# A change to a kernel

A Trainium2 kernel in raw Bass. Each change is traced through the code before it is run; then its result is given, and at the end why.

## The inputs

From the reference program:

~~~python
D_MODEL = 1024
BATCH = 1
SEQ = 256
DEPTH = 1
D_MIX = D_MODEL
ATTN_WIDTH = D_MIX // 2
CONV_WIDTH = D_MIX - ATTN_WIDTH
N_HEADS = 8
HEAD_DIM = ATTN_WIDTH // N_HEADS
CONV_KERNEL = 31
MOBA_BLOCK = 256
MOBA_TOPK = 3
Q_CHUNK = 64
ROPE_THETA = 10000.0
D_FF = -(-8 * D_MODEL // (3 * 256)) * 256
EPS = 1e-6
D_IN = 3 * ATTN_WIDTH + 2 * CONV_WIDTH
DEPTH_2 = 2
CHUNK = 64
Q_BLOCK = 128
N_MIXERS = 2
N_HEADS_2 = 16
HEAD_DIM_2 = 64
D_ATT = N_HEADS_2 * HEAD_DIM_2
SSM_GROUP = 16
D_SSM = D_MODEL
N_GROUPS = D_SSM // SSM_GROUP
STATE = 64
_FF_RAW = -(-8 * D_MODEL // 3)
D_FF_2 = -(-_FF_RAW // 256) * 256
N_FOX = (DEPTH_2 + 1) // 2
N_S5 = DEPTH_2 // 2
DT_MIN = 1e-3
DT_MAX = 1e-1
_drawn_inputs = setup_inputs
def setup_inputs(seed=0):
    out = dict(first_inputs(seed))
    for name, value in second_inputs(seed + 1).items():
        if name != "x":
            out[name + "_2"] = value
    return out
def setup_inputs(seed=0):
    import zlib
    import numpy as np
    out = dict(_drawn_inputs(seed))
    spreads = {}
    factors = {'norm1_g': 3.243,
     'glu_b': 3.31,
     'q_norm_g': 8.0,
     'k_norm_g': 8.0,
     'conv_ln_g': 3.288,
     'conv_ln_b': 3.356,
     'norm2_g': 2.704,
     'fox_q_gain_2': 4.9,
     'fox_k_gain_2': 4.862,
     's5_lam_re_2': 200.0,
     'mix_post_gain_2': 12.055,
     'ffn_pre_gain_2': 7.476,
     'ffn_post_gain_2': 42.208,
     's5_log_dt_2': 54.784,
     's5_lam_im_2': 50.032,
     's5_b_re_2': 64.0,
     's5_b_im_2': 64.0,
     's5_c_re_2': 64.0,
     's5_c_im_2': 64.0}
    for name, (base, spread) in spreads.items():
        noise = np.random.default_rng([zlib.crc32(name.encode()), seed]).standard_normal(out[name].shape)
        drawn = base * np.exp(spread * noise) if base else spread * noise
        out[name] = jnp.asarray(drawn.astype(out[name].dtype))
    for name, factor in factors.items():
        out[name] = (out[name] * factor).astype(out[name].dtype)
    return out
~~~

## The kernel

This version passes the check below. Parts that the changes do not touch are left out, as marked.

~~~python
import math
from contextlib import ExitStack
import numpy as np
import concourse.bass as bass
from concourse import mybir
F32 = mybir.dt.float32
F32R = mybir.dt.float32r
BF16 = mybir.dt.bfloat16
ACT = mybir.ActivationFunctionType
ALU = mybir.AluOpType
AX = mybir.AxisListType
P = 128
TOK = 256
RT = TOK // P
D = 1024
KT = D // P
DFF = 2816
FT = DFF // P
FP = FT // 2
EPS = 1e-6
HD = 64
H1 = 8
H2 = 16
# ... lines 24 to 29 stand in the diff
SC = 16
T = 8
NCH = TOK // T
GB = 4
NBLK = NG // GB
UNIT = 2048
RAW = 4
RING = 2
NEG = -3.0e38
NORMS = ("n1", "q", "k", "ln", "f1", "fp", "blk0", "blk1", "blk2", "blk3", "pm0", "f2", "pf0", "s", "pm1", "f3", "pf1")
NORM_COUNTS = {st: 1 if st in ("q", "k", "ln") or st[:3] == "blk" else RT for st in NORMS}
class Program:
    def __init__(self, nc, ctx, io):
        self.nc, self.ctx, self.io = nc, ctx, io
# ... lines 44 to 46 left out
    KINDS = {
# ... lines 48 to 52 left out
        "head_sums": (("q", "k", "ln", "blk0", "blk1", "blk2", "blk3"), 1),
# ... lines 54 to 60 left out
        "probs": (("a1", "a2"), {"a1": 2 * H1, "a2": 2 * H2}), "max": (("a1", "a2"), {"a1": 2 * H1, "a2": 2 * H2}),
        "scores": (("a1", "a2"), {"a1": H1, "a2": H2}), "turned": (("a1", "a2"), {"a1": H1, "a2": H2}),
        "pt": (("a1", "a2"), {"a1": H1, "a2": H2}), "out": (("a1", "a2"), {"a1": H1, "a2": H2}),
        "heads_in": (("a1", "a2"), {"a1": H1, "a2": H2}), "heads_out": (("a1", "a2"), {"a1": H1, "a2": H2}),
# ... lines 65 to 74 left out
    def sem(self, name):
        shared, _ = self.resolve(name)
        if shared not in self.sems:
            self.sems[shared] = self.ctx.enter_context(self.nc.semaphore(shared))
        return self.sems[shared]
    def past(self, name, value):
        return self.sem(name), self.resolve(name)[1] + value
    def plan_units(self):
# ... lines 83 to 108 left out
        feature_pairs("u", w_in, 3 * AW, 4)
        half_k("q", w_in, 0, 1)
        half_k("k", w_in, AW, 1)
        half_k("v", w_in, 2 * AW, 1)
# ... lines 113 to 115 left out
        for name, c0 in (("fox", D), ("q0", 0), ("v0", 2 * D), ("k1", D + 512), ("q1", 512), ("v1", 2 * D + 512),
# ... lines 117 to 121 left out
        feature_pairs("glu", io["s5_w_glu_2"][0], 0, 4)
        k_pairs("o3", io["s5_w_out_2"][0], 4)
        ffn("f3", io["ffn_w_gate_2"][1], io["ffn_w_up_2"][1], io["ffn_w_down_2"][1])
    def place(self):
# ... lines 126 to 139 left out
        self.actH = fixed("actH", [P, KT, TOK], F32R)
        self.actL = fixed("actL", [P, KT, TOK], F32R)
# ... lines 142 to 145 left out
        self.ident = fixed("ident", [P, P], F32)
        self.ones = fixed("ones", [P, P], F32)
# ... lines 148 to 151 left out
        self.vectors = fixed("vectors", [P, VCOLS + TAPS * 4], F32)
        self.vec, self.taps = self.vectors[:, 0:VCOLS], self.vectors[:, VCOLS:]
# ... lines 154 to 156 left out
        self.ss = fixed("ss", [P, 16], F32)
# ... lines 158 to 163 left out
        self.nmax, self.rsum, self.rinv = (fixed(n, [P, RT, H2], F32) for n in ("nmax", "rsum", "rinv"))
# ... lines 165 to 178 left out
        pen = Pen(P0, W0)
# ... lines 180 to 184 left out
        pen = Pen(W0)
# ... lines 186 to 190 left out
        pen = Pen(W0)
# ... lines 192 to 194 left out
        self.atmp, self.atmp2 = pen("atmp", [P, NG, 4]), pen("atmp2", [P, NG, 4])
        pen = Pen(self.where["postgain0"], self.where["postgain0"] + 8192)
        self.lamdt = pen("s5_lamdt", [P, 3, NG])
        self.small = {n: self.lamdt[:, i] for i, n in enumerate(("LR", "LI", "ldt"))}
        self.small |= {n: pen("s5_" + n, [P, NG]) for n in
                      ("dt lr th k t thr ab sh tt lrc lrb eb r1 r2 den rden em ar ai nre zr zi "
                       "m1").split()}
        pen = Pen(R0, P0)
        self.hpad = pen("hpad", [P, 4, TAPS - 1 + TOK])
        self.cacc = pen("cacc", [P, 4, TOK])
        self.csig = pen("csig", [P, 4, TOK])
        self.qn, self.kn = pen("qn", [P, RT, AW]), pen("kn", [P, RT, AW])
        self.vn = pen("vn", [P, RT, AW])
        self.qt, self.kt1 = pen("qt1", [HD, H1, TOK]), pen("kt1", [HD, H1, TOK])
# ... lines 209 to 215 stand in the diff
        self.rope = at("rope", [P, RT, 2, HD], F32, self.where["pt1"] + 2048)
        self.diag = at("diag", [P, 2 * P], F32, self.where["p1"])
        self.rtmp = at("rtmp", [P, AW], F32, self.where["p1"])
        self.rtmp2 = at("rtmp2", [P, AW], F32, self.where["pt1"])
        pen = Pen(R0, P0)
        self.gH, self.gL = pen("gH", [P, FT, TOK], F32R), pen("gL", [P, FT, TOK], F32R)
        self.sg = pen("sg", [P, 2 * TOK])
        self.prod = pen("prod", [P, 2 * TOK])
        pen = Pen(R0)
        AUG = HD + 2
        self.qa, self.ka = pen("qa", [P, RT, H2, AUG]), pen("ka", [P, RT, H2, AUG])
        self.va = pen("va", [P, RT, D])
        self.ga = pen("ga", [P, RT, D])
        self.qt2, self.kt2 = pen("qt2", [AUG, H2, TOK]), pen("kt2", [AUG, H2, TOK])
# ... lines 230 to 235 left out
        self.fT = at("fT", [H2, TOK], F32, self.where["p2"])
        pen = Pen(R0)
# ... lines 238 to 246 left out
        self.sgT, self.yoT = (at(n, [P, KT, TOK], F32, R0 + 8192 * i) for i, n in enumerate(("sgT", "yoT")))
        self.yoH, self.yoL = (at(n, [P, KT, TOK], F32R, R0 + 8192 * i) for i, n in ((2, "yoH"), (3, "yoL")))
        self.ygT = at("ygT", [P, KT, TOK], F32, self.where["Uall"])
# ... lines 250 to 256 left out
        self.ps = ctx.enter_context(nc.psum_tensor("ps", [P, 8, 512], F32))
# ... lines 258 to 270 left out
    def split_high(self, act, n0, it=0):
# ... lines 272 to 275 left out
        act.activation(self.whi[:, n0 % RING, :], self.wraw[:, n0 % RAW, :], ACT.Copy).then_inc(self.hi_done, 1)
# ... lines 277 to 281 left out
    def mm_features(self, pe, n0, bank, it=0, ready=None, order=range(KT)):
        pe.wait_ge(self.lo_done, n0 + 4 * it + 1)
        s = n0 % RING
        for f in range(2):
            out = self.ps[:, bank, f * TOK:(f + 1) * TOK]
# ... lines 287 to 314 left out
    def mm_k_pair(self, pe, n0, base, xh, xl, k0, kn, waits=(), step=1, first=None):
# ... lines 316 to 319 left out
        for k, r in order:
# ... lines 321 to 323 left out
            h, l = xh[:, k0 + k, r * P:(r + 1) * P], xl[:, k0 + k, r * P:(r + 1) * P]
            w = [[t[:, s, k * 1024 + c * 512:k * 1024 + (c + 1) * 512] for c in range(2)]
                 for t in (self.whi, self.wlo)]
            st, sp_ = k0 + k == 0, k0 + k == kn - 1
# ... lines 328 to 336 left out
    def tp_spot(self, kt, banks):
        b, h = banks[kt % len(banks)], kt // len(banks)
        return self.ps[:, b, h * TOK:(h + 1) * TOK]
    def keep_warm(self, pe, bank, count=WARM):
        for _ in range(count):
            pe.matmul(self.ps[:, bank, :].rearrange("p (a b) -> p a b", a=4), self.identb[:],
                      self.identb[:].unsqueeze(1).to_broadcast([P, 4, P]), start=True, stop=True)
    def pe_turn(self, pe, st, banks, n=KT, scaled=True):
        def one(kt, r):
# ... lines 346 to 349 left out
            return pe.transpose(out, self.nat[:, r, cols], self.ident[:])
# ... lines 351 to 363 left out
    def act_turn(self, act, st, banks, n=KT, gain=None):
        for kt in range(n):
            act.wait_ge(*self.past(st + "_transposed", kt + 1))
            g = 1.0 if gain is None else self.vec[:, gain + kt:gain + kt + 1]
            act.activation(self.actH[:, kt, :], self.tp_spot(kt, banks), ACT.Copy, scale=g)\
               .then_inc(self.sem(st + "_high_ready"), 1)
    def dve_turn(self, dve, st, banks, n=KT, gain=None):
        for kt in range(n):
# ... lines 372 to 375 left out
            else:
                i = dve.scalar_tensor_tensor(self.actL[:, kt, :], self.tp_spot(kt, banks),
                                             self.vec[:, gain + kt:gain + kt + 1], hi, ALU.mult, ALU.subtract)
            i.then_inc(self.sem(st + "_act_ready"), 1)
    def act_squares(self, act, st, src, r, *ready):
        act.wait_ge(*ready)
        act.activation(self.nat[:, r, :], src, ACT.Square, accum_out=self.ss[:, r:r + 1])\
# ... lines 383 to 390 left out
    def pool_rstd(self, pool, st, mean_of, ready, cols=None):
        for i, c in enumerate((slice(0, 1), slice(1, 2)) if cols is None else (slice(0, cols),)):
            rs = self.rs[:, c]
            pool.wait_ge(*self.past(ready, i + 1))
            pool.tensor_scalar(rs, self.ss[:, c], 1.0 / mean_of, EPS, ALU.mult, ALU.add)\
                .then_inc(self.sem(st + "_var"), 1)
            pool.wait_ge(*self.past(st + "_var", i + 1))
            pool.tensor_tensor(rs, rs, self.mhalf[:, c], ALU.pow).then_inc(self.sem(st + "_rstd"), 1)
    def dve_scale(self, dve, st):
        for r in range(RT):
            dve.wait_ge(*self.past(st + "_rstd", r + 1))
            dve.tensor_scalar(self.rdiag[:, r, :], self.ident[:], self.rs[:, r:r + 1], None, ALU.mult)\
# ... lines 403 to 405 left out
    def dve_postnorm(self, dve, st, base, gain, gain_ready, gain_value):
        dve.wait_ge(*self.past(gain_ready, gain_value))
        g = gain[:].rearrange("p (a b) -> p a b", a=2)
        for r in range(RT):
# ... lines 410 to 414 left out
            dve.scalar_tensor_tensor(self.x[:, r, :], self.nat[:, r, :], self.rs[:, r:r + 1], self.x[:, r, :],
                                     ALU.mult, ALU.add).then_inc(self.sem(st + "_x_ready"), 1)
# ... lines 417 to 426 left out
    def act_pair(self, act, st, n0, a, f0, it=0, f_step=0):
# ... lines 428 to 436 left out
        act.activation(dst, self.prod[:].rearrange("p (a b) -> p a b", a=2), ACT.Copy)\
# ... lines 438 to 495 left out
    def pool_prep(self, pool, b0, it=0, step=0):
# ... lines 497 to 504 left out
        def times(out, f, w, n):
            return pool.tensor_tensor(out, f[:, g, :].unsqueeze(3).to_broadcast([P, GB, n, SC]),
                                      w[:, g, :].unsqueeze(2).to_broadcast([P, GB, n, SC]), ALU.mult)
# ... lines 508 to 513 left out
        pool.tensor_tensor(r, r, t[:, :, 0:T, :], ALU.add).then_inc(done, 1)
# ... lines 515 to 518 left out
        pool.tensor_tensor(o, o, t[:], ALU.add).then_inc(done, 1)
    def pe_prep(self, pe, a, b0, it=0, step=0):
# ... lines 521 to 526 left out
        for i in range(GB):
            last = pe.transpose(self.ps[:, a + 2, i * P:(i + 1) * P],
                                self.rtb[:, s, i, :, :].rearrange("p t c -> p (t c)"), self.ident[:])
# ... lines 530 to 535 left out
    def act_prep(self, act, a, b0, it=0, step=0):
# ... lines 537 to 541 left out
        act.activation(self.rsb[:, s], self.ps[:, a + 2, :].rearrange("p (i c) -> p i c", i=GB), ACT.Copy)\
           .then_inc(self.sem("prep_rout"), 1)
        act.wait_ge(*self.past("prep_kmul", b + 1))
        act.activation(self.ksb[:, s, P:2 * P], self.ps[:, a + 3, 0:P], ACT.Copy)\
# ... lines 546 to 554 left out
    def pe_attention(self, pe, st, heads, qt, kt, v, p, pt, sb, tb, o_at, between=None):
# ... lines 556 to 567 left out
        def turn(h):
# ... lines 569 to 571 left out
            for i in range(3):
                last = pe.transpose(self.ps[:, tb[h % 2], i * P:(i + 1) * P], p[:, h % 2, i * P:(i + 1) * P],
                                    self.ident[:])
# ... lines 575 to 596 left out
    def act_attention(self, act, st, h, p, rsum, nmax, sb):
# ... lines 598 to 600 left out
        for r in range(RT):
            c0, nk = (0, P) if r == 0 else (P, 2 * P)
            act.activation(p[:, h % 2, c0:c0 + nk], self.ps[:, sb[h % 2], c0:c0 + nk], ACT.Exp,
                           bias=nmax[:, r, h:h + 1], accum_out=rsum[:, r, h:h + 1])\
               .then_inc(self.sem(st + "_probs"), 1)
    def dve_attention(self, dve, st, heads, pt, nmax, sb, tb, between=None):
        h0, h1 = heads
        for h in range(h0, h1 + 1):
            if h < h1:
                dve.wait_ge(*self.past(st + "_scores", h + 1))
                for r in range(RT):
                    c0, nk = (0, P) if r == 0 else (P, 2 * P)
                    dve.reduce_max(nmax[:, r, h:h + 1], self.ps[:, sb[h % 2], c0:c0 + nk], AX.X, negate=True)\
                       .then_inc(self.sem(st + "_max"), 1)
            if h > h0:
                g = h - 1
                dve.wait_ge(*self.past(st + "_turned", g + 1))
                if g >= 2:
                    dve.wait_ge(*self.past(st + "_out", g - 1))
                dve.tensor_copy(pt[:, g % 2, :], self.ps[:, tb[g % 2], 0:384]).then_inc(self.sem(st + "_pt"), 1)
            if between:
                between(h)
    def pe_heads(self, pe, st, src, heads, ready, value, banks, first_fill):
        pe.wait_ge(*self.past(ready, value))
        w = src.shape[-1]
        for f in range((heads[1] - heads[0]) // 2):
# ... lines 627 to 629 left out
            for i in range(2):
                for r in range(RT):
                    c = (2 * i + r) * P
                    last = pe.transpose(self.ps[0:w, banks[n % 2], c:c + P], src[:, r, heads[0] + 2 * f + i, :],
                                        self.ident[:])
            last.then_inc(self.sem(st + "_heads_in"), 1)
    def act_heads(self, act, st, dst, heads, banks, first_fill):
        w = dst.shape[0]
        for f in range((heads[1] - heads[0]) // 2):
# ... lines 639 to 641 left out
            act.activation(dst[:, h:h + 2, :], self.ps[0:w, banks[n % 2], :].rearrange("p (h t) -> p h t", h=2),
                           ACT.Copy).then_inc(self.sem(st + "_heads_out"), 1)
class Chain:
    def __init__(self, eng, sem):
        self.eng, self.sem, self.n = eng, sem, 0
# ... lines 647 to 650 left out
    def wait(self, n=None):
# ... lines 652 to 655 left out
def pool_constants(m, pool):
    c = Chain(pool, m.sem("pool_chain"))
    for t, v in ((m.ident, 0.0), (m.ones, 1.0), (m.tri, 1.0), (m.swap, 0.0), (m.identb, 0.0), (m.maskb, 0.0),
                 (m.mhalf, -0.5), (m.halfpi, math.pi / 2), (m.hpad[:, :, 0:TAPS - 1], 0.0)):
# ... lines 660 to 664 left out
    select(m.ident[:], ALU.not_equal, 1.0, 0, -1, 1)
# ... lines 666 to 673 left out
def cmul(c, pool, out, x, y, tmp):
# ... lines 675 to 682 left out
    c.step(pool.tensor_tensor(oi, oi, t2, ALU.add))
    c.wait()
def powers(c, pool, tr, ti, base, tmp1, tmp2, count):
# ... lines 686 to 691 left out
    while n < count - 1:
        k = min(n, count - 1 - n)
        b = [t[:, :, n:n + 1].to_broadcast([P, NG, k]) for t in (tr, ti)]
# ... lines 695 to 703 left out
def pool_s5_scalars(m, c, pool):
# ... lines 705 to 713 left out
    c(ts(s["k"], s["th"], 1.0 / TWO_PI, ROUND, ALU.mult, ALU.add))
    c(ts(s["k"], s["k"], ROUND, None, ALU.subtract))
    for i, part in enumerate((PI_A, PI_B, PI_C)):
        c(ts(s["t"], s["k"], part, None, ALU.mult))
# ... lines 718 to 722 left out
    tt(s["den"], s["den"], s["m1"], ALU.add).then_inc(m.sem("den"), 1)
def pool_s5_growth(m, c, pool):
# ... lines 725 to 735 left out
    c(tt(s["em"], s["em"], s["eb"], ALU.add))
    c.step(ts(m.magT[:], s["em"], 1.0, None, ALU.add))
# ... lines 738 to 745 left out
    for out, (a, b), (d, e), op in (("zr", ("nre", "LR"), ("ai", "LI"), ALU.add),
# ... lines 747 to 751 left out
def pool_s5_inputs(m, c, pool):
    s = m.small
    pool.wait_ge(*m.past("b_in", 16))
    z = [s[n][:].unsqueeze(2).to_broadcast([P, NG, SC]) for n in ("zr", "zi")]
    re, im = m.Bri[:, 0], m.Bri[:, 1]
    for out, a, b, op in ((m.BB1, re, im, ALU.subtract), (m.BB2, im, re, ALU.add)):
# ... lines 758 to 760 left out
def pool_s5_powers(m, c, pool):
    powers(c, pool, m.AR, m.AI, (m.small["ar"][:], m.small["ai"][:]), m.atmp, m.atmp2, T + 1)
    pool.memset(m.zero1[:], 0.0).then_inc(m.sem("powers"), 1)
def s5_power_tables(m):
    up, dn = slice(0, 64), slice(64, 128)
    rev = slice(T - 1, None, -1)
    parts = []
    for out, top, sign_t, bottom, sign_b, ks in (
            (m.F1, m.AR, 1.0, m.AI, -1.0, slice(0, T + 1)), (m.F2, m.AI, -1.0, m.AR, -1.0, slice(0, T + 1)),
            (m.G1, m.AR, 1.0, m.AI, 1.0, rev), (m.G2, m.AI, -1.0, m.AR, 1.0, rev)):
        parts += [(out[up, :, :], top[up, :, ks], sign_t), (out[dn, :, :], bottom[dn, :, ks], sign_b)]
    return parts
def pool_s5_phases(m, c, pool):
# ... lines 774 to 787 left out
    powers(c, pool, m.CT, m.ST, (cr, ci), m.ctmp1, m.ctmp2, NCH)
    c(pool.tensor_scalar(m.ST[64:128, :, :], m.ST[64:128, :, :], -1.0, None, ALU.mult))
    c.step(pool.memset(m.D0[:, :, 0:1], 0.0))
    c.step(pool.tensor_copy(m.D0[:, :, 1:NCH], mg.unsqueeze(2).to_broadcast([P, NG, NCH - 1])))
    c.wait()
    pool.memset(m.zero1[:], 0.0).then_inc(m.sem("phases"), 1)
N1, N2, MIXPRE, FFNPRE, GLUB, DWB, LNG, LNB, SKIP = 0, 8, 16, 32, 48, 56, 60, 64, 68
# ... lines 795 to 797 left out
def build(nc, io, out):
    with ExitStack() as ctx:
        m = Program(nc, ctx, io)
        sem, ps, first = m.sem, m.ps, m.first
        nmax, rsum, rinv = m.nmax, m.rsum, m.rinv
# ... lines 803 to 840 left out
        def _(pool):
            c = pool_constants(m, pool)
            m.pool_rstd(pool, "n1", D, "n1_squares")
            pool.wait_ge(*m.past("qk_in", 16 * 2))
            for i in (0, 2):
                c(pool.tensor_scalar(m.qkg[:, i, :], m.qkg[:, i, :], HD ** -0.5, None, ALU.mult))
            for i in range(2):
                for r in range(RT):
                    g = m.qkg[:, i, :]
                    c.step(pool.tensor_tensor(m.ropeg[:, i, r, 0, :], m.rope[:, r, 0, :], g, ALU.mult))
                    for h in range(2):
                        a, b = slice(32 * h, 32 * h + 32), slice(32 - 32 * h, 64 - 32 * h)
                        last = pool.tensor_tensor(m.ropeg[:, i, r, 1, a], m.rope[:, r, 1, a], m.qkg[:, i, b],
                                                  ALU.mult)
                        if (i, r, h) == (1, RT - 1, 1):
                            last.then_inc(sem("rope_ready"), 1)
# ... lines 857 to 889 stand in the diff
            with pool.Fori(0, (FP - 1) // 2) as it:
                for j in range(2):
                    m.pool_prep(pool, 1 + j, it, 2)
            for b in range(FP, NBLK):
                m.pool_prep(pool, b)
            m.pool_rstd(pool, "fp", D, "fp_squares")
            for r in range(RT):
                c.step(pool.memset(m.qa[:, r, :, HD:HD + 1], 1.0))
                c.step(pool.memset(m.ka[:, r, :, HD + 1:HD + 2], 1.0))
            for i, (t, g) in enumerate(((m.ka, 3), (m.qa, 2), (m.ka, 3), (m.qa, 2))):
                m.pool_rstd(pool, f"blk{i}", HD, f"blk{i}_head_sums", 16)
                for r in range(RT):
                    pool.wait_ge(*m.past("head_normed", 2 * i + r + 1))
                    v = t[:, r, 8 * (i // 2):8 * (i // 2) + 8, 0:HD]
                    pool.tensor_tensor(v, v, m.qkg[:, g:g + 1, :].to_broadcast([P, 8, HD]), ALU.mult)\
                        .then_inc(sem("gained"), 1)
            m.pool_rstd(pool, "pm0", D, "pm0_squares")
            m.pool_rstd(pool, "f2", D, "f2_squares")
            pool_s5_phases(m, c, pool)
            m.pool_rstd(pool, "pf0", D, "pf0_squares")
            m.pool_rstd(pool, "s", D, "s_squares")
# ... lines 911 to 918 left out
            m.pool_rstd(pool, "pm1", D, "pm1_squares")
            m.pool_rstd(pool, "f3", D, "f3_squares")
            m.pool_rstd(pool, "pf1", D, "pf1_squares")
        @block.tensor
        def _(pe):
            idn = m.ident
            pe.wait_ge(*m.past("consts", 1))
            m.keep_warm(pe, 7, 8)
            m.pe_turn(pe, "n1", (4, 5, 6, 7, 2, 3))
            for i in range(4):
                m.mm_features(pe, first["u"] + i, i, ready="n1_act_ready" if i == 0 else None)
            for name, banks in (("q", (4, 5)), ("k", (6, 7)), ("v", (0, 1))):
                if name == "v":
                    pe.wait_ge(*m.past("glu", 4))
                for h in range(2):
                    m.mm_half_k(pe, first[name] + h, banks, h)
            m.pe_heads(pe, "a1", m.qn[:].rearrange("p r (h d) -> p r h d", d=HD), (0, H1), "q_ready", 2, (2, 3), 0)
            m.keep_warm(pe, 4, 16)
            m.pe_heads(pe, "a1", m.kn[:].rearrange("p r (h d) -> p r h d", d=HD), (0, H1), "k_ready", 2, (2, 3),
# ... lines 938 to 970 stand in the diff
            pe.wait_ge(*m.past("ln_diag", 2))
            pe.matmul(ps[:, 3, 0:TOK], m.ones[:], m.diag[:], start=True, stop=True).then_inc(sem("ln_spread"), 1)
            m.mm_k_pair(pe, n + 1, 4, m.actH, m.actL, 2, KT, (("ao_act_ready", 3),))
            m.mm_k_pair(pe, n + 2, 4, m.actH, m.actL, 4, KT, (("conv_low", 1),))
            m.mm_k_pair(pe, n + 3, 4, m.actH, m.actL, 6, KT, (("conv_low", 3),), first="o1_first")
            m.keep_warm(pe, 3, 8)
            m.pe_turn(pe, "f1", (0, 1, 2, 3, 6, 7))
            m.pe_ffn(pe, "f1", 4, prep=True)
            m.keep_warm(pe, 4)
            m.pe_turn(pe, "fp", (0, 1, 2, 3, 4, 5))
            n = first["fox"]
            m.mm_half_k(pe, n, (6, 7), 0, "fp_act_ready")
            pe.wait_ge(*m.past("wf_split", 1))
            for k in range(KT):
                pe.wait_ge(*m.past("fp_act_ready", k + 1))
                o = ps[0:H2, 3, 0:TOK]
# ... lines 987 to 998 left out
            for i, banks in ((1, (4, 5)), (2, (6, 7))):
# ... lines 1000 to 1003 left out
                if i == 1:
# ... lines 1005 to 1007 left out
                    pe.matmul(ps[:, 1, H2:2 * H2], m.ones[:], lf[:, 0, :], start=True, stop=False)
# ... lines 1009 to 1038 left out
            m.keep_warm(pe, 2, 12)
# ... lines 1040 to 1043 left out
            m.keep_warm(pe, 3)
            m.pe_turn(pe, "f2", (0, 1, 2, 3, 6, 7))
            m.pe_ffn(pe, "f2", 4)
            m.keep_warm(pe, 7)
# ... lines 1048 to 1082 left out
            def swap(j, src, bank, ready, value, done):
                pe.wait_ge(*m.past(ready, value))
                pe.matmul(ps[:, bank, :], m.swap[:],
                          src[:, 16 * j:16 * j + 16, :].rearrange("p g c -> p (g c)"), start=True, stop=True)\
# ... lines 1087 to 1092 left out
            m.keep_warm(pe, 7, 12)
# ... lines 1094 to 1111 left out
            for i in range(4):
                m.mm_features(pe, first["glu"] + i, i, ready="yg_act_ready" if i == 0 else None,
# ... lines 1114 to 1117 left out
            m.keep_warm(pe, 3)
# ... lines 1119 to 1121 left out
        def _(act):
# ... lines 1123 to 1128 left out
            act.wait_ge(*m.past("vectors_in", 16))
            m.act_turn(act, "n1", (4, 5, 6, 7, 2, 3), gain=N1)
            m.split_high(act, 1)
            act.dma_start(m.qkg[:].rearrange("p a d -> p (a d)"), io["head_gains"].to_broadcast([P, 4 * HD]))\
# ... lines 1133 to 1141 left out
            for j in range(4):
                act.wait_ge(m.used, first["u"] + 3 + j // 2)
                act.activation(m.csig[:, j, :], ps[:, 2 + j // 2, (j % 2) * TOK:(j % 2 + 1) * TOK], ACT.Sigmoid,
                               bias=m.vec[:, GLUB + 4 + j:GLUB + 5 + j]).then_inc(sem("sig"), 1)
            m.split_high(act, 5)
            m.split_high(act, 6)
            m.split_high(act, 7)
            def head_squares(st, banks, unit, sq):
                act.wait_ge(m.used, unit)
                for r in range(RT):
                    act.activation(sq[:, r, :], ps[:, banks[r], :], ACT.Square).then_inc(sem(st + "_sq"), 1)
            act.wait_ge(*m.past("glu", 4))
            head_squares("q", (4, 5), first["q"] + 2, m.sq1)
            f5 = sem("s5_functions")
            act.wait_ge(*m.past("angle", 1))
            act.activation(m.sinT[:], s5["thr"], ACT.Sin).then_inc(f5, 1)
            act.activation(s5["sh"], s5["thr"], ACT.Sin, scale=0.5).then_inc(f5, 1)
            act.wait_ge(*m.past("abs_angle", 1))
            act.activation(m.cosT[:], s5["ab"], ACT.Sin, scale=-1.0, bias=m.halfpi[:]).then_inc(f5, 1)
            act.activation(s5["tt"], s5["lrc"], ACT.Tanh, scale=0.5).then_inc(f5, 1)
# ... lines 1162 to 1171 stand in the diff
            m.split_high(act, 9)
            act.wait_ge(*m.past("q_head_sums", 1))
            head_squares("k", (6, 7), first["k"] + 2, m.sq1)
            m.split_high(act, 10)
            m.split_high(act, 11)
            m.act_heads(act, "a1", m.qt, (0, H1), (2, 3), 0)
            for r in range(RT):
                act.wait_ge(m.used, first["v"] + 2)
                act.activation(m.vn[:, r, :], ps[:, r, :], ACT.Copy).then_inc(sem("v_out"), 1)
            m.act_heads(act, "a1", m.kt1, (0, H1), (2, 3), H1 // 2)
# ... lines 1182 to 1197 stand in the diff
            def cv_high(j):
                act.wait_ge(*m.past("cv_silu", j + 1))
                act.activation(m.actH[:, 4 + j, :], m.csq[:, j, :], ACT.Copy).then_inc(sem("cv_high"), 1)
            for j in range(4):
                act.activation(m.csq[:, j, :], m.cacc[:, j, :], ACT.Silu, scale=m.vec[:, LNG + j:LNG + j + 1],
                               bias=m.vec[:, LNB + j:LNB + j + 1]).then_inc(sem("cv_silu"), 1)
                if j > 0:
                    cv_high(j - 1)
            cv_high(3)
            m.split_high(act, 13)
            m.split_high(act, 14)
            for r in range(RT):
                m.act_squares(act, "f1", m.x[:, r, :], r, *m.past("f1_x_ready", r + 1))
            m.act_turn(act, "f1", (0, 1, 2, 3, 6, 7), gain=N2)
# ... lines 1212 to 1219 left out
            act.dma_start(m.fb[:], io["fox_b_f_2"].to_broadcast([P, H2])).then_inc(sem("fb_in"), 16)
            act.dma_start(m.gb[0][:], io["mix_post_gain_2"][0:1, :].to_broadcast([P, D])).then_inc(sem("gain0_in"), 16)
            act.dma_start(m.gb[1][:], io["ffn_post_gain_2"][0:1, :].to_broadcast([P, D])).then_inc(sem("gain1_in"), 16)
            m.act_turn(act, "fp", (0, 1, 2, 3, 4, 5), gain=MIXPRE)
            act.wait_ge(*m.past("wf_in", 16))
            act.activation(m.wfH[:], m.wf[:], ACT.Copy).then_inc(sem("wf_high"), 1)
# ... lines 1226 to 1228 left out
            act.activation(m.fl[:, 2], m.fl[:, 1], ACT.Exp, scale=-1.0).then_inc(sem("f_exp"), 1)
# ... lines 1230 to 1232 left out
            def block_out(i, banks):
                act.wait_ge(m.used, n + 2 * i + 2)
                half = i // 3 if i < 6 else i - 6
                for r in range(RT):
                    b = ps[:, banks[r], :]
                    if i < 6 and i % 3 < 2:
                        t = (m.ka, m.qa)[i % 3]
                        act.activation(t[:, r, 8 * half:8 * half + 8, 0:HD], b.rearrange("p (h d) -> p h d", d=HD),
                                       ACT.Copy).then_inc(sem("fox_out"), 1)
                    else:
                        f, dst = (ACT.Copy, m.va) if i < 6 else (ACT.Sigmoid, m.ga)
                        act.activation(dst[:, r, 512 * half:512 * half + 512], b, f).then_inc(sem("fox_out"), 1)
            def block_squares(i):
                if i < 6 and i % 3 < 2:
# ... lines 1247 to 1250 left out
                    for r in range(RT):
                        act.wait_ge(*m.past("fox_out", 2 * i + r + 1))
                        act.activation(m.sq2[:, r, :].rearrange("p (h d) -> p h d", d=HD),
                                       t[:, r, 8 * half:8 * half + 8, 0:HD], ACT.Square)\
# ... lines 1255 to 1263 left out
            for h in range(16):
                m.act_attention(act, "a2", h, m.p2, rsum, nmax, (0, 1))
# ... lines 1266 to 1278 left out
            act.dma_start(m.gb[0][:], io["mix_post_gain_2"][1:2, :].to_broadcast([P, D])).then_inc(sem("gain0_in"), 16)
# ... lines 1280 to 1287 left out
            act.dma_start(m.gb[1][:], io["ffn_post_gain_2"][1:2, :].to_broadcast([P, D])).then_inc(sem("gain1_in"), 16)
            m.act_turn(act, "s", (4, 5, 6, 7, 2, 3), gain=MIXPRE + 8)
            def yo_high(i):
                act.wait_ge(*m.past("gated", i + 1))
                act.activation(m.yoH[:, 2 * i:2 * i + 2, :], m.yoT[:, 2 * i:2 * i + 2, :], ACT.Copy)\
                   .then_inc(sem("yo_high"), 1)
            m.split_high(act, n + 1)
            for i in range(4):
                if i % 2 == 0:
                    act.wait_ge(m.used, n + i + 1)
                    act.activation(m.uT[:, :, :, i, :], ps[:, i, :].rearrange("p (h c t) -> p h t c", h=2, t=T),
                                   ACT.Copy).then_inc(sem("ut_a"), 1)
                if i < 3:
                    m.split_high(act, n + 2 + i)
            for h in range(2):
                act.wait_ge(*m.past("u_chunked", 2 * h + 1))
                act.activation(m.Ur[:, 8 * h:8 * h + 8, 0:4, :].rearrange("p q t c -> p t q c"),
                               ps[:, 4 + 2 * h, :].rearrange("p (t q c) -> p t q c", t=4, q=8), ACT.Copy)\
                   .then_inc(sem("ur_a"), 1)
            for b in range(2):
                act.wait_ge(*m.past("u_turned", b + 1))
                act.activation(m.Uall[:, 4 * b:4 * b + 4, :, :],
                               ps[:, b, :].rearrange("p (q j c) -> p q j c", q=4, j=4), ACT.Copy)\
                   .then_inc(sem("u_out_a"), 1)
            for b in (0, 2):
                act.wait_ge(*m.past("v_done", b + 1))
                act.activation(m.Vc[:, 4 * b:4 * b + 4, :], ps[:, 4 + b, :].rearrange("p (q s) -> p q s", q=4),
                               ACT.Copy).then_inc(sem("vc_a"), 1)
            for b in (0, 2):
                act.wait_ge(*m.past("v_turned", b + 1))
                act.activation(m.V[:].rearrange("p (j q) c -> p q j c", j=4)[:, 4 * b:4 * b + 4],
                               ps[:, b, :].rearrange("p (q j c) -> p q j c", q=4, j=4), ACT.Copy)\
                   .then_inc(sem("vo_a"), 1)
            m.split_high(act, n + 5)
            for b in (0, 2):
                act.wait_ge(*m.past("y_done", b + 1))
                act.activation(m.Ysb[:, :, 4 * b:4 * b + 4, :].rearrange("p t q c -> p q t c"),
                               ps[:, b, :].rearrange("p (q t c) -> p q t c", q=4, t=T), ACT.Copy)\
                   .then_inc(sem("y_out_a"), 1)
            for i, kt in enumerate(Y_ORDER + (None,)):
# ... lines 1328 to 1330 left out
                if i > 0:
                    act.wait_ge(*m.past("gelu", i))
                    act.activation(m.actH[:, Y_ORDER[i - 1], :], m.ygT[:, Y_ORDER[i - 1], :], ACT.Copy)\
                       .then_inc(sem("yg_high_ready"), 1)
            n = first["glu"]
# ... lines 1336 to 1352 left out
        def _(dve):
            c = Chain(dve, sem("dve_chain"))
# ... lines 1355 to 1357 left out
            dve.wait_ge(*m.past("vectors_in", 16))
# ... lines 1359 to 1361 left out
            for j in range(4):
                dve.wait_ge(*m.past("sig", j + 1))
                dve.scalar_tensor_tensor(m.hpad[:, j, TAPS - 1:], ps[:, j // 2, (j % 2) * TOK:(j % 2 + 1) * TOK],
                                         m.vec[:, GLUB + j:GLUB + j + 1], m.csig[:, j, :], ALU.add, ALU.mult)\
                   .then_inc(sem("glu"), 1)
# ... lines 1367 to 1370 left out
            taps_left = [(k, j) for k in range(TAPS) for j in range(2)]
            steps = {}
            def conv(count):
                for _ in range(min(count, len(taps_left))):
                    k, j = taps_left.pop(0)
                    w = m.taps[:, 4 * k + j:4 * k + j + 1]
                    src = m.hpad[:, j, k:k + TOK]
                    if k == 0:
                        if j == 0:
                            dve.wait_ge(*m.past("glu", 4))
                        i = dve.tensor_scalar(m.cacc[:, j, :], src, w, m.vec[:, DWB + j:DWB + j + 1], ALU.mult, ALU.add)
                    else:
                        c.wait(steps[j])
                        i = dve.scalar_tensor_tensor(m.cacc[:, j, :], src, w, m.cacc[:, j, :], ALU.mult, ALU.add)
                    steps[j] = c.step(i)
            def s5_reciprocals():
                dve.wait_ge(*m.past("s5_functions", 4))
                c(dve.tensor_scalar(s5["r2"], s5["tt"], -1.0, 1.0, ALU.mult, ALU.add))
# ... lines 1389 to 1391 left out
            def head_norms(st, banks, t, ki, unit):
                dve.wait_ge(*m.past(st + "_sq", 2))
                dve.reduce_sum(m.ss[:], m.sq1[:].rearrange("p r (h d) -> p (r h) d", d=HD), AX.X)\
                   .then_inc(sem(st + "_head_sums"), 1)
                if st == "q":
                    conv(4)
                    m.split_low(dve, unit)
                else:
                    s5_reciprocals()
                    conv(6)
# ... lines 1402 to 1404 left out
                for r in range(RT):
                    rs = m.rs[:, 8 * r:8 * r + 8].unsqueeze(2).to_broadcast([P, 8, HD])
                    c(dve.tensor_tensor(hd(m.rtmp[:]), hd(ps[:, banks[r], :]), rs, ALU.mult))
                    tb = [m.ropeg[:, ki, r, i:i + 1, :].to_broadcast([P, 8, HD]) for i in range(2)]
                    c.step(dve.tensor_tensor(hd(t[:, r, :]), hd(m.rtmp[:]), tb[0], ALU.mult))
                    halves = m.rtmp[:].rearrange("p (h a d) -> p h a d", a=2, d=32)
                    for a in range(2):
                        s_ = m.ropeg[:, ki, r, 1:2, 32 * a:32 * a + 32].to_broadcast([P, 8, 32])
                        c.step(dve.tensor_tensor(hd(m.rtmp2[:])[:, :, 32 * a:32 * a + 32], halves[:, :, 1 - a, :], s_,
                                                 ALU.mult))
                    c.wait()
                    dve.tensor_tensor(t[:, r, :], t[:, r, :], m.rtmp2[:], ALU.add).then_inc(sem(st + "_ready"), 1)
                    if st == "q" and r == 0:
                        m.split_low(dve, unit + 1)
                    dve.wait_ge(*m.past(st + "_ready", r + 1))
            conv(6)
            m.split_low(dve, 6)
            conv(4)
            m.split_low(dve, 7)
            head_norms("q", (4, 5), m.qn, 0, 8)
# ... lines 1425 to 1446 stand in the diff
                dve.tensor_tensor(m.nat[:, r, 0:AW].rearrange("p (h d) -> p h d", d=HD),
# ... lines 1448 to 1461 stand in the diff
            m.split_low(dve, 12)
            for j in range(4):
                dve.wait_ge(*m.past("cv_high", j + 1))
                dve.tensor_tensor(m.actL[:, 4 + j, :], m.csq[:, j, :], m.actH[:, 4 + j, :].bitcast(F32),
                                  ALU.subtract).then_inc(sem("conv_low"), 1)
            m.split_low(dve, 13)
            m.split_low(dve, 14)
            def residual(st, base, first, used):
                for r in range(RT):
                    dve.wait_ge(*(m.past(first, 1) if r == 0 else (m.used, used)))
                    xr = m.x[:, r, :].rearrange("p (a b) -> p a b", a=2)
                    dve.tensor_tensor(xr, xr, m.acc_row(base, r), ALU.add).then_inc(sem(st + "_x_ready"), 1)
            residual("f1", 4, "o1_first", m.first["o1"] + 4)
# ... lines 1475 to 1486 left out
            dve.tensor_copy(m.fT[:], ps[0:H2, 3, 0:TOK]).then_inc(sem("f_out"), 1)
# ... lines 1488 to 1490 left out
            c(dve.tensor_tensor(m.fl[:, 0], ps[:, 0, 0:2 * H2].rearrange("p (r h) -> p r h", r=2),
                                m.fb[:].unsqueeze(1).to_broadcast([P, RT, H2]), ALU.add))
# ... lines 1493 to 1497 left out
            def head_sums(blk):
                st = f"blk{blk}"
                dve.wait_ge(*m.past(st + "_sq", 2))
                dve.reduce_sum(m.ss[:], m.sq2[:].rearrange("p r (h d) -> p (r h) d", d=HD), AX.X)\
                   .then_inc(sem(st + "_head_sums"), 1)
            def head_norm(blk):
                dve.wait_ge(*m.past(f"blk{blk}_rstd", 1))
                t, h0 = (m.ka, m.qa)[blk % 2], 8 * (blk // 2)
                for r in range(RT):
                    v = t[:, r, h0:h0 + 8, 0:HD]
                    dve.tensor_tensor(v, v, m.rs[:, 8 * r:8 * r + 8].unsqueeze(2).to_broadcast([P, 8, HD]),
# ... lines 1509 to 1540 left out
            def half_out(half, banks, done):
# ... lines 1542 to 1544 left out
                for r in range(RT):
                    dve.tensor_tensor(m.nat[:, r, 64 * h0:64 * h0 + 512].rearrange("p (h d) -> p h d", d=HD),
                                      ps[:, banks[r], :].rearrange("p (h d) -> p h d", d=HD),
                                      rinv[:, r, h0:h0 + 8].unsqueeze(2).to_broadcast([P, 8, HD]), ALU.mult)\
                       .then_inc(sem(done), 1)
            second = False
            m.dve_attention(dve, "a2", (0, 8), m.pt2, nmax, (0, 1), (2, 3), others)
            half_out(0, (4, 5), "half_out")
            second = True
            m.dve_attention(dve, "a2", (8, 16), m.pt2, nmax, (0, 1), (2, 3), others)
# ... lines 1555 to 1604 left out
            for j in range(4):
# ... lines 1606 to 1609 left out
                c(dve.tensor_tensor(m.V[:, grp[j], :], m.V[:, grp[j], :], m.W[:, grp[j], :], ALU.add))
                dve.tensor_tensor_scan(flat(m.W[:, grp[j], :]), flat(m.D0[:, grp[j], :]), flat(m.V[:, grp[j], :]), 0.0,
                                       ALU.mult, ALU.add).then_inc(sem("scanned"), 1)
# ... lines 1613 to 1630 left out
            for i, kt in enumerate(Y_ORDER):
                j, h = divmod(kt, 2)
                dve.wait_ge(*m.past("y_turned", h + 1))
                yT = ps[:, 4 + 2 * h:6 + 2 * h, :].rearrange("p b (t j c) -> p (b t) j c", t=4, j=4)
                dve.scalar_tensor_tensor(m.ygT[:, kt, :].rearrange("p (c t) -> p t c", t=T), m.uT[:, h, :, j, :],
                                         m.vec[:, SKIP + kt:SKIP + kt + 1], yT[:, :, j, :], ALU.mult, ALU.add)\
# ... lines 1637 to 1646 left out
            n = first["glu"]
# ... lines 1648 to 1667 left out
def rope_table():
    pos = np.arange(TOK, dtype=np.float32)
# ... lines 1670 to 1674 left out
def lay_out(inputs):
# ... lines 1676 to 1678 left out
    vec = [pieces(a[n]) for n in ("norm1_g", "norm2_g", "mix_pre_gain_2", "ffn_pre_gain_2", "glu_b", "dw_b",
                                  "conv_ln_g", "conv_ln_b", "s5_d_2")]
    vec.append(np.zeros((P, VCOLS - SKIP - KT), np.float32))
    taps = a["dw_w"][0].reshape(TAPS, 4, P).transpose(2, 0, 1).reshape(P, TAPS * 4)
    arrays = {name: a[name] for name in BIG}
    arrays["vectors"] = np.concatenate(vec + [taps], 1)
# ... lines 1685 to 1692 left out
def kernel(**inputs):
# ... lines 1694 to 1699 left out
    out = nc.dram_tensor("out", (1, TOK, D), F32, kind="ExternalOutput").ap()
# ... lines 1701 to 1703 left out
~~~

## The check

Each version is built for the chip and then run in the instruction-level simulator with its race detector on. The run must end, and the outputs must be finite and agree with the reference within bounds. A version can fail by a data race, a semaphore race, a deadlock, NaN or inf, wrong values, a read of memory that it has not written, or a refusal by the build. The simulator fills memory that was never written with NaN and refuses most reads of bytes that still belong to an earlier tile.

## Change 1, to the kernel above

~~~diff
--- before.py
+++ after.py
@@ -24,6 +24,7 @@
 AW = H1 * HD
 TAPS = 31
 TAPG = 8
+PE_TAPS = 2 * TAPS
 WARM = 17
 VCOLS = 80
 NG = 64
@@ -209,7 +210,6 @@
         self.p1 = pen("p1", [P, 2, 384])
         self.pt1 = pen("pt1", [P, 2, 384])
         self.ropeg = pen("ropeg", [P, 2, RT, 2, HD])
-        self.ctmp = pen("ctmp", [P, TOK])
         self.dtaps = at("dtaps", [P, 2 * TAPG, P], F32, self.where["nat"])
         self.sq1 = at("sq1", [P, RT, AW], F32, self.where["csig"])
         self.csq = at("csq", [P, 4, TOK], F32, self.where["csig"])
@@ -857,33 +857,15 @@
                         else:
                             c.step(last)
             pool_s5_scalars(m, c, pool)
-            pool.wait_ge(*m.past("vectors_in", 16))
-            pool.wait_ge(*m.past("glu", 3))
-            def conv(k0, k1):
-                acc = m.cacc[:, 2, :]
-                for k in range(k0, k1):
-                    w = m.taps[:, 4 * k + 2:4 * k + 3].to_broadcast([P, TOK])
-                    src, out = m.hpad[:, 2, k:k + TOK], acc if k == 0 else m.ctmp[:]
-                    c(pool.tensor_tensor(out, src, w, ALU.mult))
-                    if k == 0:
-                        c(pool.tensor_tensor(acc, acc, m.vec[:, DWB + 2:DWB + 3].to_broadcast([P, TOK]), ALU.add))
-                    elif k < TAPS - 1:
-                        c(pool.tensor_tensor(acc, acc, m.ctmp[:], ALU.add))
-                    else:
-                        pool.tensor_tensor(acc, acc, m.ctmp[:], ALU.add).then_inc(sem("conv_pool"), 1)
-            conv(0, 5)
             m.pool_rstd(pool, "q", HD, "q_head_sums", 16)
-            conv(5, 7)
             m.pool_rstd(pool, "k", HD, "k_head_sums", 16)
-            conv(7, TAPS)
             pool_s5_growth(m, c, pool)
-            m.pool_rstd(pool, "ln", AW, "ln_head_sums", 2)
             pool_s5_powers(m, c, pool)
             pool_s5_inputs(m, c, pool)
+            m.pool_rstd(pool, "ln", AW, "ln_head_sums", 2)
             m.pool_rstd(pool, "f1", D, "f1_squares")
             pool.wait_ge(*m.past("c_in", 16))
-            pool.wait_ge(*m.past("tables_a", 4))
-            pool.wait_ge(*m.past("tables_d", 4))
+            pool.wait_ge(*m.past("tables_a", 8))
             for b in range(2):
                 pool.memset(m.ksb[:, b, 0:P], 0.0).then_inc(sem(f"prep_stored{b}"), 1)
             m.pool_prep(pool, 0)
@@ -938,33 +920,28 @@
                        H1 // 2)
             pe.wait_ge(*m.past("a1_heads_out", H1))
             pe.wait_ge(*m.past("v_out", 2))
-            def conv_and_norm(i):
-                h, part = divmod(i, 3)
-                if h < 4:
-                    for k in range(TAPG * h + 3 * part, min(TAPG * h + 3 * part + 3, TAPG * h + TAPG, TAPS)):
-                        if k % TAPG == 0:
-                            pe.wait_ge(*m.past("dtaps_ready", h + 1))
-                        last = pe.matmul(ps[:, 2, 0:TOK], m.dtaps[:, k % (2 * TAPG), :], m.hpad[:, 3, k:k + TOK],
-                                         start=(k == 0), stop=(k == TAPS - 1))
-                    if part == 2:
-                        last.then_inc(sem("conv_tensor"), 1)
-                elif (h, part) == (6, 0):
-                    pe.wait_ge(*m.past("conv_done", 1))
-                    pe.wait_ge(*m.past("conv_pool", 1))
-                    for j in range(4):
-                        last = pe.matmul(ps[:, 3, 0:TOK], m.ones[:], m.cacc[:, j, :], start=(j == 0), stop=(j == 3))
-                    last.then_inc(sem("ln_sum"), 1)
-                elif (h, part) == (7, 0):
-                    pe.wait_ge(*m.past("ln_sq", 1))
-                    for r in range(RT):
-                        for j in range(4):
-                            last = pe.matmul(ps[:, 3, r:r + 1], m.csq[:, j, r * P:(r + 1) * P], m.ones[:, 0:1],
-                                             start=(j == 0), stop=(j == 3))
-                    last.then_inc(sem("ln_second"), 1)
+            def conv(i):
+                for f in range(3 * i, min(3 * i + 3, PE_TAPS)):
+                    part, k = divmod(f, TAPS)
+                    if f % TAPG == 0:
+                        pe.wait_ge(*m.past("dtaps_ready", f // TAPG + 1))
+                    tap = pe.matmul(ps[:, 2, part * TOK:(part + 1) * TOK], m.dtaps[:, f % (2 * TAPG), :],
+                                    m.hpad[:, 3 - part, k:k + TOK], start=(k == 0), stop=(k == TAPS - 1))
+                    if f % TAPG == TAPG - 1 or f == PE_TAPS - 1:
+                        tap.then_inc(sem("conv_tensor"), 1)
             m.pe_attention(pe, "a1", (0, H1), m.qt, m.kt1, m.vn, m.p1, m.pt1, (4, 5), (6, 7),
-                           lambda r, h: ps[:, r, h * HD:(h + 1) * HD], conv_and_norm)
-            m.keep_warm(pe, 6, 7)
+                           lambda r, h: ps[:, r, h * HD:(h + 1) * HD], conv)
+            pe.wait_ge(*m.past("conv_done", 2))
+            for j in range(4):
+                last = pe.matmul(ps[:, 3, 0:TOK], m.ones[:], m.cacc[:, j, :], start=(j == 0), stop=(j == 3))
+            last.then_inc(sem("ln_sum"), 1)
             m.pe_turn(pe, "ao", (0, 1, 2), n=4, scaled=False)
+            pe.wait_ge(*m.past("ln_sq", 1))
+            for r in range(RT):
+                for j in range(4):
+                    last = pe.matmul(ps[:, 3, r:r + 1], m.csq[:, j, r * P:(r + 1) * P], m.ones[:, 0:1],
+                                     start=(j == 0), stop=(j == 3))
+            last.then_inc(sem("ln_second"), 1)
             n = first["o1"]
             ao = (("ao_act_ready", 1),)
             m.mm_k_pair(pe, n, 4, m.actH, m.actL, 0, KT, ao)
@@ -1162,10 +1139,10 @@
             act.activation(s5["eb"], s5["lrb"], ACT.Exp).then_inc(f5, 1)
             m.split_high(act, 8)
             def tap_diagonals(g):
-                ks = range(TAPG * g, min(TAPG * g + TAPG, TAPS))
-                for k in ks:
-                    i = act.activation(m.dtaps[:, k % (2 * TAPG), :], m.ident[:], ACT.Copy,
-                                       scale=m.taps[:, 4 * k + 3:4 * k + 4])
+                for f in range(TAPG * g, min(TAPG * g + TAPG, PE_TAPS)):
+                    part, k = divmod(f, TAPS)
+                    i = act.activation(m.dtaps[:, f % (2 * TAPG), :], m.ident[:], ACT.Copy,
+                                       scale=m.taps[:, 4 * k + 3 - part:4 * k + 4 - part])
                 i.then_inc(sem("dtaps_ready"), 1)
             act.wait_ge(*m.past("n1_transposed", KT))
             tap_diagonals(0)
@@ -1182,16 +1159,16 @@
             tap_diagonals(1)
             for h in range(H1):
                 m.act_attention(act, "a1", h, m.p1, rsum, nmax, (4, 5))
-                if h < 2:
+                if h < 6:
                     act.wait_ge(*m.past("conv_tensor", h + 1))
                     tap_diagonals(2 + h)
-                if h == 5:
-                    act.wait_ge(*m.past("ln_centred", 1))
-                    act.activation(m.csq[:], m.cacc[:], ACT.Square).then_inc(sem("ln_sq"), 1)
+                else:
+                    act.wait_ge(*m.past("powers", 1))
+                    for out, src, sign in s5_power_tables(m)[4 * (h - 6):4 * (h - 5)]:
+                        act.activation(out, src, ACT.Copy, scale=sign).then_inc(sem("tables_a"), 1)
             m.act_turn(act, "ao", (0, 1, 2), n=4)
-            act.wait_ge(*m.past("powers", 1))
-            for out, src, sign in s5_power_tables(m)[:4]:
-                act.activation(out, src, ACT.Copy, scale=sign).then_inc(sem("tables_a"), 1)
+            act.wait_ge(*m.past("ln_centred", 1))
+            act.activation(m.csq[:], m.cacc[:], ACT.Square).then_inc(sem("ln_sq"), 1)
             m.split_high(act, 12)
             act.wait_ge(*m.past("ln_second", 1))
             act.wait_ge(*m.past("ln_normed", 1))
@@ -1425,22 +1402,16 @@
             head_norms("k", (6, 7), m.kn, 1, 10)
             m.split_low(dve, 10)
             m.split_low(dve, 11)
-            def conv_and_norm(h):
-                if h < 5:
-                    conv(12)
-                if h == 4:
-                    dve.wait_ge(*m.past("conv_tensor", 4))
+            def conv_part(h):
+                if h < 7:
+                    conv(6)
+                if h in (4, 7):
+                    j = 3 if h == 4 else 2
+                    dve.wait_ge(*m.past("conv_tensor", 4 if h == 4 else 8))
                     c.wait()
-                    dve.tensor_scalar(m.cacc[:, 3, :], ps[:, 2, 0:TOK], m.vec[:, DWB + 3:DWB + 4], None, ALU.add)\
-                       .then_inc(sem("conv_done"), 1)
-                if h == 5:
-                    dve.wait_ge(*m.past("ln_sum", 1))
-                    dve.scalar_tensor_tensor(m.cacc[:], ps[:, 3:4, 0:TOK].to_broadcast([P, 4, TOK]), -1.0 / AW,
-                                             m.cacc[:], ALU.mult, ALU.add).then_inc(sem("ln_centred"), 1)
-                if h == 7:
-                    dve.wait_ge(*m.past("ln_second", 1))
-                    dve.tensor_copy(m.ss[:, 0:2], ps[:, 3, 0:2]).then_inc(sem("ln_head_sums"), 1)
-            m.dve_attention(dve, "a1", (0, H1), m.pt1, nmax, (4, 5), (6, 7), conv_and_norm)
+                    dve.tensor_scalar(m.cacc[:, j, :], ps[:, 2, (3 - j) * TOK:(4 - j) * TOK],
+                                      m.vec[:, DWB + j:DWB + j + 1], None, ALU.add).then_inc(sem("conv_done"), 1)
+            m.dve_attention(dve, "a1", (0, H1), m.pt1, nmax, (4, 5), (6, 7), conv_part)
             dve.wait_ge(*m.past("a1_out", H1))
             c(dve.reciprocal(rinv[:, :, 0:H1], rsum[:, :, 0:H1]))
             for r in range(RT):
@@ -1448,14 +1419,16 @@
                                   ps[:, r, :].rearrange("p (h d) -> p h d", d=HD),
                                   rinv[:, r, 0:H1].unsqueeze(2).to_broadcast([P, H1, HD]), ALU.mult)\
                    .then_inc(sem("ao_nat_ready"), 1)
+            dve.wait_ge(*m.past("ln_sum", 1))
+            dve.scalar_tensor_tensor(m.cacc[:], ps[:, 3:4, 0:TOK].to_broadcast([P, 4, TOK]), -1.0 / AW,
+                                     m.cacc[:], ALU.mult, ALU.add).then_inc(sem("ln_centred"), 1)
             m.dve_turn(dve, "ao", (0, 1, 2), n=4)
+            dve.wait_ge(*m.past("ln_second", 1))
+            dve.tensor_copy(m.ss[:, 0:2], ps[:, 3, 0:2]).then_inc(sem("ln_head_sums"), 1)
             dve.wait_ge(*m.past("ln_rstd", 1))
             for r in range(RT):
                 dve.tensor_scalar(m.diag[:, r * P:(r + 1) * P], m.ident[:], m.rs[:, r:r + 1], None, ALU.mult)\
                    .then_inc(sem("ln_diag"), 1)
-            dve.wait_ge(*m.past("powers", 1))
-            for out, src, sign in s5_power_tables(m)[4:]:
-                dve.tensor_scalar(out, src, sign, None, ALU.mult).then_inc(sem("tables_d"), 1)
             dve.wait_ge(*m.past("ln_spread", 1))
             dve.tensor_tensor(m.cacc[:], m.cacc[:], ps[:, 3:4, 0:TOK].to_broadcast([P, 4, TOK]), ALU.mult)\
                .then_inc(sem("ln_normed"), 1)
~~~

### Trace

1. The hunks in order.
 - `PE_TAPS = 62` is added.
 - `ctmp` goes.
 - The Pool convolution of column block 2 goes, with its `vectors_in`, `glu` and `conv_pool` links. The "ln" rstd moves behind the powers and inputs. `tables_a` is awaited at 8 and `tables_d` is dropped.
 - PE convolves blocks 3 and 2 into the two halves of PSUM bank 2. The layer-norm sums move after the attention, in bank 3.
 - ACT builds eight tap groups and all eight tables.
 - DVE convolves blocks 0 and 1 at six steps per head, evacuates bank 2 at h=4 and h=7, and does the norm steps later.

2. PE tap indices: `part, k = divmod(f, TAPS)`.
 - i=0 gives f=0..2 in part 0.
 - i=10 gives f=30 (part 0, k=30, stop), f=31 (part 1, k=0, start) and f=32.
 - i=20 gives f=60 and 61, the last with stop.
 - The old code reached i=21 through `(7, 0)`, so i=20 occurs.
 - Part 0 reads `hpad[:, 3]` and part 1 reads `hpad[:, 2]`. ACT scales by tap column `4k+3-part`, the same block. The values match.

3. Does the start at f=31 destroy part 0? The Trainium skill's PSUM page says the clear covers a whole bank's bits but not its data. Part 0 has finished accumulating at f=30, so its data stays. Part 1 then accumulates only its own columns.

4. The `dtaps` ring has 16 slots, and group g uses slots of g mod 2. ACT writes group 2+h after `conv_tensor` h+1.
 - Group 2 waits for f=7 (i=2), and PE needs it at f=16 (i=5).
 - Group 4 waits for f=23 (i=7), and PE needs it at f=32 (i=10).
 - Group 7 waits for f=47 (i=15), and PE needs it at f=56 (i=18).
 - Increments come at f=7, 15, 23, 31, 39, 47, 55 and 61, eight in all. Each overwrite follows its readers.
 - ACT at head h waits for calls near PE head h, so the printed lines show no cycle. The body of `pe_attention` is partly left out.

5. DVE convolution count. Before attention it runs 6+4+4+6=20 steps. Heads 0 to 6 add 7·6=42. The total is 62=31·2, so `taps_left` is empty before h=7. The `c.wait()` at h=7 follows the last step, so `conv_done` 2 covers blocks 0 and 1 as well as 3 and 2.

6. Source of the inputs: `hpad` blocks are guarded for PE by `glu` 4 before the v unit and by `consts`. Every removed Pool wait belonged to the removed Pool work, and no printed use of `ctmp` or `conv_pool` remains.

7. The first evacuation. DVE at h=4 does `dve.wait_ge(*m.past("conv_tensor", 4 ...))`, then reads `ps[:, 2, 0:256]`. Is PE finished with bank 2 then?
 - The fourth increment is at f=31, so 30 taps, f=32..61, remain. All write `ps[:, 2, 256:512]`.
 - In the old code the fourth increment came at k=30, PE's last convolution write, so that read had the bank to itself.

8. What could hold PE back from f=32 onward during that read?
 - The conv function's only wait is `dtaps_ready`. Group 4 comes from ACT at head 2 and group 5 from ACT at head 3 after f=31. Neither needs `conv_done`.
 - `conv_done` is awaited by PE only after the whole attention.
 - The other link from DVE is attention's own traffic. Before the read DVE has signalled the maxima of head 4 and `pt` for g=3. Head 5's maxima and `pt` for g=4 come after it.
 - PE may therefore run the calls lying between those signals, around i=12..15 (f=36..47). DVE meanwhile is doing `conv(6)` and then the evacuation. Nothing printed orders those taps against the read.

9. Do disjoint columns rescue it? The same page says a TensorE write and a VectorE read in one bank and quadrant at once collide even at disjoint columns, and that guards must go by bank. Both accesses span all 128 partitions of bank 2. This is an unordered bank conflict.

10. The h=7 evacuation waits for `conv_tensor` 8, set at f=61. No tap follows, and the "ao" transposes into bank 2 come after `conv_done` 2. That one is clean.

11. Reuse of `nat`: `dtaps` lies there. DVE writes `nat` after attention, past its `conv_tensor` 8 wait, so all tap reads are over.

12. Layer norm.
 - PE writes sums to bank 3 and signals `ln_sum`; DVE centres and signals `ln_centred`; ACT squares into `csq`; PE waits `ln_sq` and overwrites bank 3 with second moments.
 - DVE copies after `ln_second`, then Pool makes the rstd.
 - DVE centres before its "ao" turn, and ACT turns "ao" before squaring. PE sends sums, then transposes, then waits `ln_sq`. The printed order forms no cycle.

13. Tables: slices [0:4] at h=6 and [4:8] at h=7 give eight increments, matching `tables_a` 8. ACT's `powers` wait depends on Pool's q and k norms, growth and powers, none of which needs attention in the printed lines. Pool's "ln" rstd now follows `powers`, so it does not block it. The placement of `F1` to `G2` is left out, so whether their earlier writes overlap live attention data cannot be checked.

14. Weighing: counts, tap ring, values and the moved norm chain hold where printed. The fault is the h=4 DVE read of bank 2's first half, with PE still free to write its second half. The forecast is a data race by PSUM bank. The main doubt is whether an omitted attention wait or the detector's treatment of disjoint columns spares it.

Verdict before the run: it fails with a data race (chance of passing: 27 in 100).

### Result

The version failed with a data race.

~~~text
PsumBankConflict: PSUM bank conflict (core 0): DVE READ(ps) and the earlier PE WRITE(ps) both use PSUM bank 2, partitions 0-31, and nothing orders them: the earlier instruction is PE instruction #506 and engine DVE is only synchronized with PE instructions through #485.
Prior Instruction I-1610 :  PE Matmult out=[dt.float32@ps_set+1280:[[4096, 128], [1, 256]]] in=[dt.float32@hpad_120_set+590:[[1144, 128], [1, 256]], dt.float32@dtaps_131_set+128:[[2048, 128], [1, 128]]] start_tensor_calc=False stop_tensor_calc=False tile_size=(128, 128) tile_position=(0, 0) 
Current Instruction I-7016 : DVE TensorScalarPtr wait:S[dve_chain]>=67 out=[dt.float32@cacc_121_set+768:[[1024, 128], [1, 256]]] in=[dt.float32@ps_set+1024:[[4096, 128], [1, 256]], dt.float32@vectors_64_set+59:[[204, 128], [1, 1]]] op0=AluOpType.add reverse0=False op1=AluOpType.bypass reverse1=False apply_transpose=False is_tensor_scalar_addr=False is_scalar_tensor_tensor=False is_tensor_tensor_scan=False negate_second_output=False  update:S[conv_done]++1
~~~

## Trying a fix

Steps 7 to 9 found this. DVE I-7016 reads `ps+1024`, the first half of bank 2, for `cacc[:, 3]`; PE I-1610 writes `ps+1280`, its second half, from `hpad` block 2. DVE is synchronized only through PE #485, while the writer is #506.

~~~diff
--- before.py
+++ after.py
@@ -926,5 +926,5 @@
                     if f % TAPG == 0:
                         pe.wait_ge(*m.past("dtaps_ready", f // TAPG + 1))
-                    tap = pe.matmul(ps[:, 2, part * TOK:(part + 1) * TOK], m.dtaps[:, f % (2 * TAPG), :],
+                    tap = pe.matmul(ps[:, 2 + part, 0:TOK], m.dtaps[:, f % (2 * TAPG), :],
                                     m.hpad[:, 3 - part, k:k + TOK], start=(k == 0), stop=(k == TAPS - 1))
                     if f % TAPG == TAPG - 1 or f == PE_TAPS - 1:
@@ -1410,5 +1410,5 @@
                     dve.wait_ge(*m.past("conv_tensor", 4 if h == 4 else 8))
                     c.wait()
-                    dve.tensor_scalar(m.cacc[:, j, :], ps[:, 2, (3 - j) * TOK:(4 - j) * TOK],
+                    dve.tensor_scalar(m.cacc[:, j, :], ps[:, 5 - j, 0:TOK],
                                       m.vec[:, DWB + j:DWB + j + 1], None, ALU.add).then_inc(sem("conv_done"), 1)
             m.dve_attention(dve, "a1", (0, H1), m.pt1, nmax, (4, 5), (6, 7), conv_part)
~~~

Block 3 stays in bank 2 and block 2 moves to bank 3, idle during attention after `a1_heads_out`. The early read then shares no bank with the remaining taps, and the `ln_sum` matmuls enter bank 3 only after `conv_done` 2. Counts and waits stay as they were. The remaining risk is a hidden fault later on: the table writes at heads 6 and 7 may overlap live data whose placement is not printed. Passing is likelier than not. Chance of passing: 77 in 100.

The patched version passed the check.

The run confirms that the reported conflict is gone and that no other fault stops the simulated run; the patched version was not run on a chip. The patch cures the fault: it adds no wait, keeps the overlap of the head 4 read with the later taps, and gives up only the packing of both parts into one bank. That bank 3 is idle during the attention was read from the banks passed to `pe_attention`, whose body is partly left out; the passing run supports it. The forecast's worry about the table writes at heads 6 and 7 did not come true.

## Why change 1 failed

The deciding rule is in the message and in the Trainium skill's PSUM page: guard by bank and quadrant, since disjoint columns still collide. In the kernel before the change the fourth `conv_tensor` increment came at k=30, the last convolution write to bank 2, so the same wait covered the bank. On a chip, an overlap in time would raise `PSUM_COLLISION` and could return wrong data, by that page. Not run there.

The trace in hindsight. Steps 7 to 9 decided it, and they hold apart from one range.

Step 8 is false in that range, "around i=12..15 (f=36..47)": the reported write is tap k=18 of part 1, so f=49, in call i=16. The step also lists only groups 4 and 5, while f=48 and 49 need group 6, which ACT builds at head 4 after `conv_tensor` 5 (f=39); that does not need `conv_done` either. The range rested on the left-out body of `pe_attention`.

Step 6 overstates one thing: the removed Pool wait on `tables_d` guarded `pool_prep`, which remains. It is replaced by `tables_a` at 8, as steps 1 and 13 say, so nothing is lost.

The first result settles both doubts of step 14: no omitted wait spared the read, and the detector does not exempt disjoint columns. The patched version also bears out steps 4, 12 and 13 as far as one simulated schedule can.

To carry over. When two accumulations that used to be separate are packed into the halves of one PSUM bank, check that every TensorE write to the bank, in the quadrants that an evacuation reads, is ordered either before or after that evacuation, even where it writes other columns.
